# A change to a kernel

A Trainium2 kernel in raw Bass. Each change is traced through the code before it is run; then its result is given, and at the end why.

## The inputs

From the reference program:

~~~python
D_MODEL = 1024
BATCH = 1
SEQ = 256
DEPTH = 2
POOL_WINDOWS = (2, 4, 8, 16)
POOL_GROUPS = len(POOL_WINDOWS)
POOL_GROUP_DIM = D_MODEL // POOL_GROUPS
POOL_WIDTH = POOL_GROUPS * POOL_GROUP_DIM
ATTN_GROUPS = ((128, 1), (512, 4), (2048, 16))
HEADS_PER_GROUP = 4
N_HEADS = HEADS_PER_GROUP * len(ATTN_GROUPS)
HEAD_DIM = D_MODEL // 8
ATTN_WIDTH = N_HEADS * HEAD_DIM
ATTN_OUT = HEADS_PER_GROUP * HEAD_DIM
Q_BLOCK = 64
NEG_INF = -1e30
N_BUCKETS = 32
MAX_DISTANCE = 1024
D_FF = ((8 * D_MODEL // 3 + 255) // 256) * 256
CONV_WIDTH = 3
EPS = 1e-6
SPLITS = [int(s) for s in np.cumsum([POOL_WIDTH, ATTN_WIDTH, ATTN_WIDTH, ATTN_WIDTH, D_MODEL])]
IN_WIDTH = POOL_WIDTH + 3 * ATTN_WIDTH + 2 * D_MODEL
DEPTH_2 = 1
GRID_W = 64
CTX_LEN = 256
HEAD_DIM_2 = D_MODEL // 16
A_HEADS = 4
B_HEADS = 4
C_HEADS = 8
A_WIDTH = A_HEADS * HEAD_DIM_2
B_WIDTH = B_HEADS * HEAD_DIM_2
C_WIDTH = C_HEADS * HEAD_DIM_2
MIX_WIDTH = A_WIDTH + B_WIDTH + C_WIDTH
HGRN_CHUNK = 16
def setup_inputs(seed=0):
    out = dict(first_inputs(seed))
    for name, value in second_inputs(seed + 1).items():
        if name != "x":
            out[name + "_2"] = value
    return out
def setup_inputs(seed=0):
    import zlib
    import numpy as np
    out = dict(_drawn_inputs(seed))
    spreads = {}
    factors = {'pool_scale': 3.872,
     'norm1': 3.139,
     'conv_b': 17.528,
     'rel_bias': 2.947,
     'norm1_gain_2': 7.641,
     'norm2_gain_2': 36.6,
     'b_ada_2': 2.704,
     'hgrn_gn_gain_2': 64.0,
     'rwkv_w_up_2': 32.208,
     'rwkv_a0_2': 8.0,
     'rwkv_kk_scale_2': 64.0,
     'rwkv_k_a_2': 8.0,
     'rwkv_ln_gain_2': 64.0,
     'rwkv_ln_bias_2': 64.0,
     'na_q_gain_2': 64.0,
     'na_k_gain_2': 64.0,
     'na_rpb_2': 64.0,
     'b_router_group_2': 51.848,
     'b_router_expert_2': 64.0,
     'norm2': 5.626,
     'ctx_2': 3.043,
     'c_ctx_2': 4.304,
     'rwkv_w0_2': 8.0}
    for name, (base, spread) in spreads.items():
        noise = np.random.default_rng([zlib.crc32(name.encode()), seed]).standard_normal(out[name].shape)
        drawn = base * np.exp(spread * noise) if base else spread * noise
        out[name] = jnp.asarray(drawn.astype(out[name].dtype))
    for name, factor in factors.items():
        out[name] = (out[name] * factor).astype(out[name].dtype)
    return out
~~~

## The kernel

This version passes the check below. Parts that the changes do not touch are left out, as marked.

~~~python
from contextlib import ExitStack
import numpy as np
import concourse.bass as bass
from concourse import mybir
F32 = mybir.dt.float32
U32 = mybir.dt.uint32
ALU = mybir.AluOpType
ACT = mybir.ActivationFunctionType
AX_X = mybir.AxisListType.X
P = 128
D = 1024
KT = D // P
S = 256
# ... lines 14 to 18 left out
BLOCK = 4096
# ... lines 20 to 29 left out
AW = N_HEADS * HD
# ... lines 31 to 40 left out
    jobs = [("x1", j, "dve") for j in range(4)]
# ... lines 42 to 119 left out
def first_constants():
    hot = np.zeros((N_BUCKETS + 1, NG, 512), np.float32)
    for g, (window, dilation) in enumerate(GROUPS):
# ... lines 123 to 126 left out
        for i, x in enumerate(d.tolist()):
# ... lines 128 to 131 left out
    for g, w in enumerate(POOL_WINDOWS):
# ... lines 133 to 138 left out
CTX = 256
T2 = S + CTX
# ... lines 141 to 153 left out
CH = 64
NCH = T2 // CH
# ... lines 156 to 165 left out
    VEC2[_name] = (_r, _n)
    _r += _n
N_VEC2 = _r
# ... lines 169 to 175 stand in the diff
AREAS2 = (48, 6832, 17664, 23744, 27840)
IN_CHANNELS = {("aq", 0): (0, (0, P)), ("ff", 0): (2, (0,)), ("ff", 1): (2, (P,)), ("fb", 0): (3, (0,)), ("fb", 1): (3, (P,)),
               ("cq", 0): (5, (0, P)), ("cq", 1): (6, (0, P)), ("ck", 0): (7, (0,)), ("ck", 1): (7, (P,)),
# ... lines 179 to 187 left out
SPLIT_BEHIND = {("aq", 0): 3, ("ag", 0): 4, ("ff", 1): 5, ("fb", 1): 6, ("ai", 1): 7, ("cq", 0): 8, ("ck", 0): 9, ("ck", 1): 10,
                ("cv", 1): 11, ("b", 0): 13, ("b", 2): 14, ("b", 4): 15}
def step_chunks(i):
# ... lines 191 to 202 stand in the diff
def mixer_steps():
    steps = [("proj", job) for job in (("aq", 0), ("ag", 0), ("ff", 0), ("ff", 1), ("fb", 0), ("fb", 1), ("ai", 0), ("ai", 1),
                                       ("cq", 0), ("cq", 1))]
    steps += [("carry", 0), ("diag", 0)]
    beside = [("ck", j) for j in range(4)] + [("cv", j) for j in range(3)]
# ... lines 208 to 216 stand in the diff
        if step == "proj" and g in SPLIT_BEHIND:
            with_splits.append(("split", SPLIT_BEHIND[g]))
            if g == ("fb", 1):
                with_splits.append(("carry_in", 0))
        if step == "hsum":
            with_splits.append(("split", 12))
    steps = with_splits
    i = 0
    for n, group_step in enumerate(GROUP_STEPS):
        steps.append(("group", group_step))
        if group_step in PREPARE:
# ... lines 228 to 233 stand in the diff
    assert i == NA_STEPS
# ... lines 235 to 243 stand in the diff
        return [("wz", g, "act"), ("az", g, "act")]
    if stage == "products":
        return [("LH", g, "act"), ("LT", g, "act"), ("L1", g, "act"), ("tk", g, "act"), ("ta", g, "act"), ("tkk", g, "act"),
                ("M2T", g, "dve"), ("NN", g, "dve")]
    if stage == "G":
        return [("W2", g, "act"), ("G", g, "act")]
    if stage == "H":
        return [("HN", g, "act"), ("H", g, "act"), ("PH", g, "dve")]
    if stage == "Psi":
        return [("PS", g, "act"), ("GT", g, "act")]
    n = int(stage[-1])
    if stage[0] == "M":
# ... lines 256 to 259 left out
def second_plan():
    jobs = [("vec", 0, "dve")]
    jobs += [("xc", j, "dve") for j in range(4)] + [("xl", j, "dve") for j in range(4)]
    for step, g in MIXER_STEPS:
        if step == "proj":
            jobs.append(g + ("dve" if g[0] == "b" else "act",))
# ... lines 266 to 272 left out
            jobs += [("cross", j, "act") for j in range(2)]
        elif step == "hsum":
            jobs += [("ho", t, "act") for t in range(2)]
# ... lines 276 to 282 stand in the diff
            jobs += [("kn", j, "dve") for j in range(2)]
        elif step == "vtok":
            jobs += [("vt", j, "act") for j in range(2)] + [("vh", 0, "act")]
        elif step == "near":
# ... lines 287 to 289 left out
            elif part_of == 1 and p:
                jobs.append(("no", p - 1, "dve"))
            elif part_of == 5:
                jobs += [("nt", 2 * p + i, "act") for i in range(2)]
        elif step == "group":
            jobs += group_jobs(*g)
    jobs.append(("mt", 0, "act"))
# ... lines 297 to 306 left out
JOB2 = {(name, j): n for n, (name, j, _) in enumerate(JOBS2)}
# ... lines 308 to 311 left out
def taken_order():
    order = list(EMPTIED_ORDER)
    for p in range(NA_PAIRS):
        late = ("ns", 2 * p + 1, "dve")
        order.remove(late)
        at = MIXER_STEPS.index(("near", NA_PARTS * p + 1))
        behind = [job for step, g in MIXER_STEPS[:at] if step == "group" for job in group_jobs(*g)]
# ... lines 319 to 323 left out
QUADS = ("vt", "ta", "tkk", "LT", "L1", "M2T", "T1", "XU", "W2", "G", "H", "PH", "PS")
def second_banks():
    order = [job[:2] for job in EMPTIED_ORDER if job[0] != "wout"]
    for j, after in enumerate((("st", 4), ("st", 5), ("y", 0), ("y", 0))):
        order.insert(order.index(after) + 1 + (j == 3), ("wout", j))
    bank, earlier, n = {}, {}, 0
    emptied_at = {job[:2]: at for at, job in enumerate(taken_order())}
    last, taken_at = [None] * 8, [-1] * 8
    tail = False
    for job in order:
        own = 1
        if job == ("mt", 0):
# ... lines 336 to 344 left out
        elif job[0] in QUADS:
# ... lines 346 to 400 left out
class Area:
    pass
# ... lines 403 to 410 left out
def build(nc, d, out):
    ctx = ExitStack()
    with ctx:
# ... lines 414 to 423 left out
        wring = sb("wring", [P, SLOTS, BLOCK])
# ... lines 425 to 427 left out
        ident = sb("ident", [P, P])
# ... lines 429 to 447 left out
        at = [0]
        def part(*shape):
            n = int(np.prod(shape))
            v = R[:, at[0]:at[0] + n]
            at[0] += n
            if len(shape) == 1:
                return v
            names = "abcd"[:len(shape)]
            return v.rearrange(f"p ({' '.join(names)}) -> p {' '.join(names)}", **dict(zip(names, shape)))
# ... lines 457 to 470 left out
        vtok = part(ST, AW)
# ... lines 472 to 485 left out
        at[0] = logit_at
# ... lines 487 to 591 left out
        at[0] = 0
# ... lines 593 to 616 left out
        st = part(80)
# ... lines 618 to 622 left out
        pB_r, pB_k, pB_v = part(2, S), part(2, T2), part(2, T2)
        ctxb = R[:, at[0] - 2 * S - 4 * T2:at[0] - 2 * S - 4 * T2 + ST * D].rearrange("p (t n) -> p t n", t=ST)
        pB_w, pB_a, pB_g = part(T2), part(T2), part(S)
# ... lines 626 to 628 left out
        assert x_area <= mark and x_area - 896 - 7 * RPB_C >= x_area - 2 * S - 4 * T2 - 2 * T2 - S + ST * D
        mixflat = mixtok[:, :, :].rearrange("p t n -> p (t n)")
        normf, vrows = mixflat[:, 0:D], mixflat[:, D:D + P]
        cq, ck, cv = part(4, S), part(4, T2), part(4, 512)
# ... lines 633 to 637 left out
        spread_of = attn_c[0:8, P + 2 * S + 78:P + 2 * S + 78 + 4 * P]
# ... lines 639 to 642 left out
        fF, kF, fB, kB = part(2, T2), part(2, T2), part(2, T2), part(2, T2)
# ... lines 644 to 647 left out
        hT = part(KT, T2)
# ... lines 649 to 653 left out
        assert at[0] <= R_SIZE - BLOCK, at[0]
        assert (e_area, route_area, f_area, n_area - KT * T2, n_area) == AREAS2, (e_area, route_area, f_area, n_area - KT * T2, n_area)
        def raw2(n, ring):
            o, width = (n % 2) * (BLOCK // 2), IN2[n][1]
# ... lines 658 to 663 left out
        nL = mixtok[:, :, A_W:A_W + T2]
# ... lines 665 to 667 left out
        ring_at = [2 * BLOCK]
        def ring_part(*shape):
            n = int(np.prod(shape))
            v = wring[:, :, :].rearrange("p s n -> p (s n)")[:, ring_at[0]:ring_at[0] + n]
            ring_at[0] += n
            if len(shape) == 1:
                return v
            names = "abcd"[:len(shape)]
            return v.rearrange(f"p ({' '.join(names)}) -> p {' '.join(names)}", **dict(zip(names, shape)))
        XS, XP = ring_part(2, S), ring_part(2, S)
        Qd, Kd = ring_part(2, 2, S), ring_part(2, 2, S)
        Ksum = ring_part(2, S)
        AT, ATx = ring_part(2, ST, 2, P), ring_part(2, 2, 2, P)
        kcT, hst = ring_part(2, ST, A_W), ring_part(2, 2, P)
# ... lines 682 to 703 stand in the diff
        kk_sq = (ring_part(T2), ring_part(T2))
# ... lines 705 to 714 stand in the diff
        at[0] = R_SIZE - BLOCK
        ahead = [Area(), Area()]
        w = ahead[0]
        w.sw, w.aa, w.cc, w.tmp1, w.kap, w.kh, w.alp = part(T2), part(T2), part(T2), part(T2), part(T2), part(T2), part(T2)
        w.tmp2, w.dend = part(S), st[:, 32:40]
        w = ahead[1]
        w.tmp2, w.dend = part(S), st[:, 0:8]
        assert at[0] <= R_SIZE
        w.sw, w.aa, w.cc, w.tmp1 = (states[:, 2 * i:2 * i + 2, :, :].rearrange("p a g t -> p (a g t)") for i in range(4))
        w.kap, w.kh, w.alp = (x.rearrange("p c t -> p (c t)") for x in (Psi[:, 2, :, :], Psi[:, 3, :, :], PhiT[:, 2, :, :]))
        def inputs_of(g):
            return (work if g < 2 else ahead)[g % 2]
        at[0] = x_area
        yb, ysq, nSA, bo, gg = part(8, 64), part(8, 64), part(4, LCH, 64), part(8), part(8, 64)
        assert at[0] <= r_area
        at[0] = route_area
# ... lines 731 to 740 left out
        ring_more = [R[:, R_SIZE - (i + 1) * BLOCK:R_SIZE - i * BLOCK] for i in range(more)]
        assert at[0] <= R_SIZE - (more - 1) * BLOCK, (at[0], "router")
        h2T = part(KT, S)
        assert at[0] <= x_area
        at[0] = turn_area
# ... lines 746 to 755 left out
        assert at[0] <= R_SIZE - more * BLOCK, (at[0], "experts")
# ... lines 757 to 760 left out
        full2, moe_full, moe_used = sem("full2"), sem("moe_full"), sem("moe_used")
# ... lines 762 to 770 left out
        dve_emptied2 = sem("dve_emptied2")
# ... lines 772 to 789 left out
        def wait_emptied2(eng, job):
            who, n = EMPTIED2[job]
            eng.wait_ge(act_emptied2 if who == "act" else dve_emptied2, n)
# ... lines 793 to 816 left out
        def mod_col(c, part_of, k):
            m = VEC2["mod"][0] + 16 * c + 8 * part_of + k
            return cols2[:, m:m + 1]
# ... lines 820 to 828 stand in the diff
        @block.sync
        def _(sp):
            def source(l, name, j):
# ... lines 832 to 1049 left out
        def _(pe):
# ... lines 1051 to 1064 left out
            def keep_clock(b, left, right, n):
                for _ in range(n):
                    pe.matmul(b, left, right, start=True, stop=True)
# ... lines 1068 to 1080 left out
            for l in range(DEPTH):
# ... lines 1082 to 1212 left out
                for i in range(N_DOWN):
                    if l == DEPTH - 1 and i == 3:
                        wait_emptied(pe, l, ("up", FT - 1))
                        pe.wait_ge(vec_in, 16 * N_VEC2_DMA)
                        pe.transpose(bank2("vec", 0)[:, 0:N_VEC2], vrows[0:N_VEC2, :], ident[0:N_VEC2, 0:N_VEC2]).then_inc(full2, 1)
# ... lines 1218 to 1233 left out
            def fill(name, j):
                n = JOB2[(name, j)]
                assert n == done2[0], (name, j, JOBS2[done2[0]])
                done2[0] += 1
                return open_bank(name, j)
            def open_bank(name, j):
                for job in EARLIER2[(name, j)]:
                    wait_emptied2(pe, job)
                return pair2(name, j) if name in QUADS else bank2(name, j)
# ... lines 1243 to 1274 left out
            def turn4(name, j, src):
                b = fill(name, j)
                for kk_ in range(2):
                    for t in range(ST):
                        mm = pe.transpose(b[:, kk_ * S + t * P:kk_ * S + t * P + P], src(2 * j + kk_, t), ident[:, :])
# ... lines 1280 to 1288 left out
            def to_parity(b, lhs, rhs):
                for n in range(NCH // 2):
# ... lines 1291 to 1296 left out
            def to_heads(b, *terms):
                for n in range(NCH // 2):
                    for i, (lhs, rhs) in enumerate(terms):
# ... lines 1300 to 1312 left out
            def level(name, j, parts):
                b = [fill(name, j + par) for par in range(2)]
                for i, (q_of, k_of, pr, ts, tq) in enumerate(parts):
# ... lines 1316 to 1321 left out
            idn = lambda q, c: ident[q, q]
# ... lines 1323 to 1325 left out
            every, lat = range(NCH), range(LCH)
            def group_step(stage, g):
                dr, pr = g // 2, g % 2
                w, x = work[pr], inputs_of(g)
                if stage == "gates":
                    q = slice(64 * dr, 64 * dr + 64)
                    b = fill("wz", g)
                    pe.matmul(b[:, :], wup[q, pr * P:(pr + 1) * P], pB_w[q, :], start=True, stop=True).then_inc(full2, 1)
# ... lines 1334 to 1341 stand in the diff
                    b = fill("LT", g)
                    to_parity(b, ck_(x.alp), ck_(x.kap)).then_inc(full2, 1)
                    b = fill("L1", g)
                    to_parity(b, ck_(x.kap), ck_(x.alp)).then_inc(full2, 1)
                    b = fill("tk", g)
                    heads64(b, every, ck_(x.kap), idn, out=by_halves).then_inc(full2, 1)
                    for name, src in (("ta", x.alp), ("tkk", x.kh)):
# ... lines 1349 to 1351 left out
                    to_parity(b, ck_(x.kh), ck_(x.kap)).then_inc(full2, 1)
                    b = fill("NN", g)
                    rg = rh[:, g, :]
                    heads64(b, lat, ck_(x.alp), ck_(rg))
                    heads64(b, lat, ck_(x.kh), ck_(rg), out=lambda c: c + LCH).then_inc(full2, 1)
                elif stage == "G":
# ... lines 1358 to 1362 left out
                    to_parity(b, hh_(w.XT), hh_(w.kapt)).then_inc(full2, 1)
                elif stage == "H":
# ... lines 1365 to 1371 left out
                    to_heads(b, (w.G, w.alpt)).then_inc(full2, 1)
                elif stage == "Psi":
                    wait_emptied2(pe, ("H", g))
                    b = fill("PS", g)
                    to_heads(b, (w.kht, vtk[:, pr, :, :]), (w.alpt, w.Hfull)).then_inc(full2, 1)
                    b = fill("GT", g)
                    heads64(b, lat, hh_(w.kapt), hh_(w.XT)).then_inc(full2, 1)
                elif stage[0] == "M":
                    n = int(stage[-1])
# ... lines 1381 to 1385 left out
                    to_heads(b, (w.LT, w.X)).then_inc(full2, 1)
                else:
                    n = int(stage[-1])
# ... lines 1389 to 1423 left out
            for step, g in MIXER_STEPS:
                if step == "proj":
                    project(*g)
                elif step == "carry":
                    pe.wait_ge(kc_ready, 2)
                    for dr in range(2):
                        b = fill("kcT", dr)
                        for t in range(ST):
                            for pr in range(2):
                                mm = pe.transpose(b[:, t * A_W + pr * P:t * A_W + (pr + 1) * P],
                                                  Kd[:, dr, pr, t * P:(t + 1) * P], ident[:, :])
# ... lines 1435 to 1475 left out
                elif step == "qsum":
                    pe.wait_ge(late_in, 32)
                    pe.wait_ge(nsq_ready, 2)
                    for j, (src, width) in enumerate(((nrot, S), (nsq, T2))):
                        b = fill("qs", j)
                        for i in range(4):
                            mm = pe.matmul(b[0:8, 0:width], halves[:, 6 - 2 * i:14 - 2 * i], src[:, i, :], start=i == 0, stop=i == 3)
                        mm.then_inc(full2, 1)
# ... lines 1484 to 1498 stand in the diff
                        pe.wait_ge(late_in, 64)
                    src = (cq, cq, ck, ck)[g]
                    b = fill("rope", g)
# ... lines 1502 to 1504 left out
                elif step == "knorm":
                    pe.wait_ge(kksq_ready, 1)
                    for pr in range(2):
# ... lines 1508 to 1514 stand in the diff
                    b = fill("vh", 0)
                    for pr in range(2):
                        mm = heads64(b, lat, lambda q, c: pB_v[q, pr, 64 * c:64 * c + 64], idn, out=lambda c: LCH * pr + c)
# ... lines 1518 to 1524 stand in the diff
                    group_step(*g)
            pe.wait_ge(mixa_ready, 1)
            turn4("mt", 0, lambda k, t: mixtok[:, t, k * P:(k + 1) * P])
# ... lines 1528 to 1532 left out
            def gate_out():
                pe.wait_ge(th_ready, 2)
                b = fill("gg", 0)
                for pr in range(2):
                    for c in lat:
                        for hd in range(2):
                            q = slice(64 * hd, 64 * hd + 64)
                            o = 64 * (LCH * pr + c)
                            mm = pe.matmul(b[q, o:o + 64], pB_g[:, 64 * c:64 * c + 64],
                                           gup[:, (2 * pr + hd) * 64:(2 * pr + hd) * 64 + 64], start=True, stop=True)
                mm.then_inc(full2, 1)
            def bonus():
                pe.wait_ge(bonus_in, 1)
                b = fill("bon", 0)
                for pr in range(2):
                    for c in lat:
                        for hd in range(2):
                            q = slice(64 * hd, 64 * hd + 64)
                            o = LCH * pr + c
                            mm = pe.matmul(b[q, o:o + 1], ksum[q, pr, 64 * c:64 * c + 64], ones_blk[q, 64 * hd:64 * hd + 1],
                                           start=True, stop=True)
                mm.then_inc(full2, 1)
            def y_out(b, pr, first):
                for c in lat:
                    for hd in range(2):
                        q = slice(64 * hd, 64 * hd + 64)
                        o = b[q, 64 * (LCH * pr + c):64 * (LCH * pr + c) + 64]
                        for dr in range(2):
# ... lines 1561 to 1565 left out
                            else:
                                pe.matmul(o, rh[q, g, 64 * c:64 * c + 64], states[q, i, g, :], start=False, stop=False,
# ... lines 1568 to 1571 left out
            for i in range(1, 7):
# ... lines 1573 to 1583 left out
                elif i == 3:
                    y_bank = open_bank("y", 0)
                    y_out(y_bank, 0, True)
                elif i == 4:
                    wait_emptied2(pe, ("mt", 0))
# ... lines 1589 to 1739 left out
        def _(act_eng):
            a = act_eng
            a.dma_start(ident[:, :], d["c_ident"]).then_inc(ident_in, 16)
# ... lines 1743 to 1934 left out
            def take(job, dst, func=ACT.Copy, scale=1.0, n=512, split=None):
                b = full_bank(job)
                if job[0] in QUADS:
                    dst = dst.rearrange("p (b n) t -> p b (n t)", b=2)
                else:
                    b = b[:, 0:n]
                    if split:
                        b = b.rearrange("p (c s) -> p c s", c=split)
                a.activation(dst, b, func, scale=scale).then_inc(act_emptied2, 1)
# ... lines 1944 to 1948 left out
            def project(name, j):
                if name == "aq":
                    take((name, j), aq[:, :, :], split=2)
# ... lines 1952 to 1956 left out
                elif name == "ai":
                    take((name, j), ai[:, 2 * j:2 * j + 2, :], split=2)
                elif name == "ag":
                    take((name, j), ag[:, :, :], ACT.Silu, split=2)
                elif name == "cq":
                    take((name, j), cq[:, 2 * j:2 * j + 2, :], split=2)
                elif name == "cv":
                    t, c = 2 * (j % 2), slice((j // 2) * 256, (j // 2 + 1) * 256)
                    take((name, j), cv[:, t:t + 2, c], split=2)
# ... lines 1966 to 1970 left out
                else:
                    take((name, j), ck[:, j, :])
            def near(i):
# ... lines 1974 to 1985 left out
                elif part_of == 5:
                    for hd in range(2):
                        if p and hd == 0:
                            wait_full2(a, ("no", p - 1))
                        take(("nt", 2 * p + hd), nPT[:, hd, :, :], split=4)
            def exponentials(g, second):
                x = inputs_of(g)
                a.wait_ge(exp_in, 2 * g + 1 + second)
                if second:
                    a.activation(x.kap, x.kap, ACT.Exp, scale=-DECAY).then_inc(exp_out, 1)
                else:
                    c = VEC2["rwkv_k_a_2"][0] + g % 2
                    a.activation(x.tmp1, x.aa, ACT.Identity, scale=cols2[:, c:c + 1], bias=kam[:, g % 2:g % 2 + 1])
                    a.activation(x.tmp2[:, 0:S], x.cc[:, 0:S], ACT.Exp, scale=-DECAY)
                    a.activation(x.alp, x.cc, ACT.Exp, scale=DECAY)
                    a.activation(x.dend, x.cc[:, (CH - 1 if g < 2 else 0)::CH], ACT.Exp, scale=-DECAY).then_inc(exp_out, 1)
            def group_step(stage, g):
                dr, pr = g // 2, g % 2
                w = work[pr]
                if stage == "gates":
                    x = inputs_of(g)
                    for name, dst, vec in (("wz", x.sw, "rwkv_w0_2"), ("az", x.aa, "rwkv_a0_2")):
                        c = VEC2[vec][0] + g
                        b = full_bank((name, g))
                        a.activation(dst, b, ACT.Sigmoid, bias=cols2[:, c:c + 1]).then_inc(act_emptied2, 1)
# ... lines 2011 to 2019 stand in the diff
                    take(("L1", g), w.X[:, :, :], scale=-1.0)
                    take(("tk", g), w.kapt[:, :, :], split=NCH)
                    take(("ta", g), w.alpt[:, :, :])
                    take(("tkk", g), w.kht[:, :, :])
                elif stage == "G":
                    take(("W2", g), w.W2[:, :, :], split=NCH)
                    take(("G", g), w.G[:, :, :], split=NCH)
                elif stage == "H":
                    take(("HN", g), Hn[:, g, :, :], n=S, scale=-1.0, split=LCH)
                    take(("H", g), w.Hfull[:, :, :], scale=-1.0)
                elif stage == "Psi":
                    take(("PS", g), Psi[:, g, :, :], split=NCH)
                    take(("GT", g), GT[:, g, :, :], n=S, split=LCH)
                elif stage[0] == "M":
                    take(("T1", 8 * g + int(stage[-1])), w.T1[:, :, :], split=NCH)
            for step, g in MIXER_STEPS:
                if step == "proj":
# ... lines 2037 to 2042 left out
                elif step == "carry":
                    for j in range(2):
                        take(("kcT", j), kcT[:, j, :, :], split=2)
# ... lines 2046 to 2057 left out
                elif step == "cross":
                    for j in range(2):
                        take(("cross", j), ATx[:, j, :, :, :].rearrange("p d r s -> p (d r) s"), split=4)
                elif step == "hsum":
                    for t in range(2):
                        take(("ho", t), ho[:, t, :], n=A_W)
# ... lines 2064 to 2066 left out
                    a.activation(nrot[:, :, :], cq[:, :, :], ACT.Square).then_inc(nsq_ready, 1)
                    a.activation(nsq[:, :, :], ck[:, :, :], ACT.Square).then_inc(nsq_ready, 1)
# ... lines 2069 to 2071 left out
                elif step == "qsum":
                    wait_emptied2(a, ("qs", 1))
                    a.activation(nst[0:8, :, :], nst[0:8, :, :], ACT.Sqrt).then_inc(nroot_ready, 1)
                elif step == "knorm":
                    a.wait_ge(kn_ready, 1)
                    a.activation(kk_sq[0], kk_sq[0], ACT.Sqrt)
                    a.activation(kk_sq[1], kk_sq[1], ACT.Sqrt).then_inc(kroot_ready, 1)
                elif step == "vtok":
                    for pr in range(2):
# ... lines 2081 to 2087 stand in the diff
                elif step == "group":
                    group_step(*g)
                elif step == "prepare" and g[1] in (1, 2):
                    exponentials(g[0], g[1] - 1)
            take(("mt", 0), mixT[:, 0:2, :], split=2)
            take(("gg", 0), gg[:, :, :], split=8)
            take(("bon", 0), bo, n=8)
            take(("y", 0), yb[:, :, :], split=8)
# ... lines 2096 to 2100 left out
            take(("bT", 0), mixT[:, 2:4, :], split=2)
            a.dma_start(moe_c, d["c2_moe"][:, 0:2 * P + S // SLOTS_E]).then_inc(moe_c_in, 16)
            a.dma_start(slot_no, d["c2_moe"][:, 2 * P + S // SLOTS_E:]).then_inc(moe_c_in, 16)
            for j in range(4):
# ... lines 2105 to 2109 left out
                take(("hx", j), h2T[:, 4 * half:4 * half + 4, t * P:(t + 1) * P], split=4)
# ... lines 2111 to 2142 left out
        def _(v):
# ... lines 2144 to 2481 left out
            def near_logits(p, hd):
# ... lines 2483 to 2491 left out
                v.tensor_scalar(L[:, S:T2], b[:, S:T2], H2 ** -0.5, None, ALU.mult).then_inc(dve_emptied2, 1)
# ... lines 2493 to 2507 left out
            def mask(m, dr, n=NCH):
                return rw_mask[:, 2 * dr + m:2 * dr + m + 1, :].broadcast_to([P, n, 64])
            def merge(n, dr):
                return rw_merge[:, 6 * dr + n:6 * dr + n + 1, :].broadcast_to([P, NCH, 64])
            def merge4(n, dr):
                return rw_merge[:, 6 * dr + n:6 * dr + n + 1, :].unsqueeze(1).broadcast_to([P, 2, NCH // 2, 64])
            def mask4(m, dr):
                return rw_mask[:, 2 * dr + m:2 * dr + m + 1, :].unsqueeze(1).broadcast_to([P, 2, NCH // 2, 64])
# ... lines 2516 to 2522 left out
            idb = id64.unsqueeze(1).broadcast_to([P, NCH, 64])
            def prepare(g, piece):
                dr, pr, x = g // 2, g % 2, inputs_of(g)
                if piece == 0:
                    wait_emptied2(v, ("az", g))
                    rm = reset[:, dr, :]
                    if dr == 0:
                        v.tensor_tensor_scan(x.cc, rm, x.sw, 0.0, ALU.mult, ALU.add).then_inc(exp_in, 1)
                    else:
                        v.tensor_tensor_scan(x.cc[:, ::-1], rm[:, ::-1], x.sw[:, ::-1], 0.0, ALU.mult, ALU.add)\
                            .then_inc(exp_in, 1)
                    v.wait_ge(exp_in, 2 * g + 1)
                elif piece == 1:
                    v.tensor_tensor(x.kap, x.cc, x.sw, ALU.subtract).then_inc(exp_in, 1)
                elif piece == 2:
                    v.wait_ge(exp_out, 2 * g + 1)
                    chain(v.tensor_tensor(x.tmp1, x.tmp1, pB_k[:, pr, :], ALU.mult))
                    chain(v.tensor_tensor(x.aa, x.aa, kunit[:, pr, :], ALU.mult))
                elif piece == 3:
                    if dr == 0:
                        chain(v.tensor_copy(ksum[:, pr, :], x.tmp1[:, 0:S]))
                    else:
                        chain(v.tensor_tensor(ksum[:, pr, :], ksum[:, pr, :], x.tmp1[:, 0:S], ALU.add))
                    chain(v.tensor_tensor(x.kh, x.tmp1, x.alp, ALU.mult))
                    chain(v.tensor_tensor(x.alp, x.aa, x.alp, ALU.mult))
                elif piece == 4:
                    chain(v.tensor_tensor(rh[:, g, :], pB_r[:, pr, :], x.tmp2[:, 0:S], ALU.mult))
                    v.wait_ge(exp_out, 2 * g + 2)
                    chain(v.tensor_tensor(x.kap, x.kap, kunit[:, pr, :], ALU.mult))
                else:
                    v.tensor_tensor(work[pr].ends, idb, x.dend.unsqueeze(2).broadcast_to([P, NCH, 64]), ALU.mult)\
                        .then_inc(group_ready, 1)
# ... lines 2555 to 2571 stand in the diff
                    v.copy_predicated(w.X[:, :, :], merge(0, 1 - dr), idb).then_inc(inverse_begun, 1)
                    v.tensor_tensor(h4(w.M2T), b4(("M2T", g)), mask4(0, dr), ALU.mult).then_inc(dve_emptied2, 1)
                    if g == 0:
# ... lines 2575 to 2577 left out
                elif stage == "H":
# ... lines 2579 to 2581 left out
                elif stage[0] == "X":
                    n = int(stage[-1])
# ... lines 2584 to 2586 left out
            for step, g in MIXER_STEPS:
                if step == "proj" and g[0] == "b":
# ... lines 2589 to 2591 left out
                elif step == "carry_in":
# ... lines 2593 to 2599 left out
                    for pr in range(2):
                        chain(v.tensor_tensor_scan(XS[:, pr, 0:CTX - 1][:, ::-1], fF[:, pr, S + 1:T2][:, ::-1],
                                                   zeros[:, 0:CTX - 1], 1.0, ALU.mult, ALU.add))
                        chain(v.tensor_tensor_scan(XP[:, pr, 1:CTX], fB[:, pr, S:T2 - 1], zeros[:, 0:CTX - 1], 1.0,
                                                   ALU.mult, ALU.add))
                    v.tensor_tensor(Kd[:, 0, :, :], kF[:, :, S:T2], XS[:, :, :], ALU.mult).then_inc(kc_ready, 1)
                    v.tensor_tensor(Kd[:, 1, :, :], kB[:, :, S:T2], XP[:, :, :], ALU.mult).then_inc(kc_ready, 1)
# ... lines 2607 to 2645 left out
                elif step == "qsum":
                    for j, dst in enumerate((nst[0:8, 0, :], nst[0:8, 1:3, :].rearrange("p a s -> p (a s)"))):
# ... lines 2648 to 2650 left out
                    v.reciprocal(nst[0:8, :, :], nst[0:8, :, :]).then_inc(nrec_ready, 1)
                elif step == "ksq":
                    for pr in range(2):
                        chain(v.tensor_scalar(kunit[:, pr, :], pB_k[:, pr, :], col("rwkv_kk_scale_2", pr), None, ALU.mult))
                        ins = v.tensor_tensor(kk_sq[pr], kunit[:, pr, :], kunit[:, pr, :], ALU.mult)
                        if pr == 0:
# ... lines 2657 to 2667 stand in the diff
                    b = full_bank(("rope", g)).rearrange("p (i s) -> p i s", i=2)
                    if g == 0:
                        v.wait_ge(late_in, 64)
# ... lines 2671 to 2673 left out
                    wait_emptied2(v, ("rope", g))
                    if g == 3:
                        v.memset(st[:, 63:64], 0.0).then_inc(qk_turned, 1)
                elif step == "knorm":
# ... lines 2678 to 2681 left out
                elif step == "kunit":
# ... lines 2683 to 2685 left out
                    chain(v.tensor_tensor(kunit[:, g, :], kunit[:, g, :], t_, ALU.mult))
                elif step == "early":
# ... lines 2688 to 2700 left out
                elif step == "group":
                    group_step(*g)
                elif step == "prepare":
                    prepare(*g)
            v.wait_ge(rc_ready, 1)
            for pr in range(2):
                chain(v.scalar_tensor_tensor(ksum[:, pr, :], ksum[:, pr, :], col("rwkv_r_k_2", pr), pB_r[:, pr, :],
# ... lines 2708 to 2973 left out
~~~

## The check

Each version is built for the chip and then run in the instruction-level simulator with its race detector on. The run must end, and the outputs must be finite and agree with the reference within bounds. A version can fail by a data race, a semaphore race, a deadlock, NaN or inf, wrong values, a read of memory that it has not written, or a refusal by the build. The simulator fills memory that was never written with NaN and refuses most reads of bytes that still belong to an earlier tile. The race detector takes semaphore waits and drains, with what follows from them, as order. Queue order serves between TensorE's matmuls and transposes, except in the row-tile case below; on another engine it does not order a compute instruction's write after an earlier compute instruction's read, whatever the distance. It also counts as data races, when nothing orders them, two engines on one PSUM bank and 32-partition quadrant, reads included; two matmuls from different row tiles of one tiling mode into one bank and quadrant; and two Pool instructions in which different Q7 cores both read or both write the same 16 partitions, the cores being counted from each operand's start partition. A wait on an engine's compute instruction covers its earlier compute instructions. Most reads of SBUF or PSUM bytes last written under another tensor's name are refused, padding included.

## Change 1, to the kernel above

~~~diff
--- before.py
+++ after.py
@@ -169,7 +169,7 @@
 N_VEC2_DMA = 17
 BACK = (4, 7, 2, 3)
 IN2 = [(0, 256), (1024, 256), (256, 256), (512, 256), (768, 256), (2432, 256), (2688, 256), (2944, 256), (3200, 256),
-       (3456, 256), (3712, 256), (1280, 256), (1536, 256), (1792, 256), (2048, 256), (2304, 128)]
+       (3456, 256), (3712, 256), (1280, 256), (1536, 256), (2048, 256), (1792, 256), (2304, 128)]
 BLOCKS2 = [("w_out_2", 512 * j, 512) for j in range(2)]
 N_BASE_DMA, N_EARLY_DMA, N_MOD_DMA = 13, 3, 2
 EXPERT_ORDER = (4, 2, 3, 5, 6, 7, 8, 0, 9, 1, 10, 11)
@@ -191,12 +191,11 @@
     f = (4 + i) if i < 4 else i - 4
     b = (7 - i) if i < 4 else 7 - i
     return f, b
-GROUP_STAGES = ("gates", "products", "MX1", "XMX1", "MX2", "XMX2", "MX3", "XMX3", "MX4", "XMX4", "MX5", "XMX5",
+GROUP_STAGES = ("products", "MX1", "XMX1", "MX2", "XMX2", "MX3", "XMX3", "MX4", "XMX4", "MX5", "XMX5",
                 "G", "H", "Psi")
-GROUP_STEPS = [("gates", g) for g in range(4)]
-GROUP_STEPS += [(stage, 2 * dr + pr) for dr in range(2) for stage in GROUP_STAGES[1:] for pr in range(2)]
+GROUP_STEPS = [(stage, 2 * dr + pr) for dr in range(2) for stage in GROUP_STAGES for pr in range(2)]
 PREP_PIECES = 5
-PREPARE = {(stage, 1): (2 + n // PREP_PIECES, n % PREP_PIECES) for n, stage in enumerate(GROUP_STAGES[2:12])}
+PREPARE = {(stage, 1): (2 + n // PREP_PIECES, n % PREP_PIECES) for n, stage in enumerate(GROUP_STAGES[1:11])}
 assert len(PREPARE) == 2 * PREP_PIECES
 PREPARE[("Psi", 0)] = (2, PREP_PIECES)
 PREPARE[("Psi", 1)] = (3, PREP_PIECES)
@@ -208,9 +207,13 @@
     for n in range(len(LEVELS)):
         steps += [("level", n), ("proj", beside[n])]
     steps += [("cross", 0), ("proj", ("cv", 3)), ("hsum", 0), ("proj", ("b", 0)), ("hout", 0)]
-    steps += [("proj", ("b", 1)), ("qsum", 0), ("proj", ("b", 2)), ("ksq", 0), ("proj", ("b", 3)), ("early", 0), ("proj", ("b", 4)),
-              ("qnorm", 0), ("knorm", 0), ("kunit", 0), ("kunit", 1), ("proj", ("b", 5)), ("rope", 0), ("rope", 1), ("vtok", 0),
-              ("proj", ("b", 6)), ("tanh", 0), ("proj", ("b", 7)), ("bstart", 0)]
+    steps += [("proj", ("b", 1)), ("qsum", 0), ("proj", ("b", 2)), ("ksq", 0), ("proj", ("b", 3)), ("early", 0), ("qnorm", 0),
+              ("proj", ("b", 4)), ("tanh", 0), ("qnorm", 1), ("knorm", 0), ("kunit", 0), ("kunit", 1), ("proj", ("b", 5)),
+              ("bstart", 0), ("group", ("gates", 0)), ("group", ("gates", 1))]
+    steps += [("prepare", at) for at in ((0, 0), (0, 1), (1, 0), (0, 2), (1, 1), (0, 3), (0, 4), (0, 5))]
+    steps += [("proj", ("b", 6)), ("qnorm", 2), ("proj", ("b", 7))]
+    steps += [("prepare", (1, piece)) for piece in (2, 3, 4, 5)]
+    steps += [("group", ("gates", 2)), ("group", ("gates", 3))]
     with_splits = []
     for step, g in steps:
         with_splits.append((step, g))
@@ -228,6 +231,8 @@
             steps.append(("prepare", PREPARE[group_step]))
         if n in ROPES_AT:
             steps.append(("rope", ROPES_AT[n]))
+        if group_step == ("MX2", 1):
+            steps.append(("vtok", 0))
         for _ in range(NEAR_AT[n]):
             steps.append(("near", i))
             i += 1
@@ -235,9 +240,8 @@
     return steps
 NA_PAIRS, NA_PARTS = 8, 6
 NA_STEPS = NA_PAIRS * NA_PARTS + 2
-ROPES_AT = {5: 2, 7: 3}
-NEAR_AT = [int(8 <= n < 32 and n % 2 == 1) if n < 32 else 1 + int(n % 3 == 0) for n in range(len(GROUP_STEPS))]
-NEAR_AT[-4:] = [2, 2, 2, NA_STEPS - 6 - sum(NEAR_AT[:-4])]
+ROPES_AT = {2: 0, 4: 1, 6: 2, 8: 3}
+NEAR_AT = [int(n > 8 and n % 2 == 1) if n < 28 else 1 + int(n % 5 in (0, 3)) for n in range(len(GROUP_STEPS))]
 MIXER_STEPS = mixer_steps()
 def group_jobs(stage, g):
     if stage == "gates":
@@ -276,7 +280,7 @@
         elif step == "qsum":
             jobs += [("qs", j, "dve") for j in range(2)]
         elif step == "qnorm":
-            jobs += [("qn", j, "dve") for j in range(6)]
+            jobs += [("qn", 2 * g + j, "dve") for j in range(2)]
         elif step == "rope":
             jobs.append(("rope", g, "dve"))
         elif step == "knorm":
@@ -682,22 +686,26 @@
         assert ring_at[0] <= SLOTS * BLOCK
         IP, IS = fF[:, :, 0:S], fB[:, :, 0:S]
         ring_at[0] = 2 * BLOCK
-        nsq, nrot, nst = ring_part(4, T2), ring_part(4, S), ring_part(3, S)
-        def group_area(take, decay_end):
-            w = Area()
-            w.sw, w.aa, w.cc, w.tmp1, w.tmp2 = take(T2), take(T2), take(T2), take(T2), take(T2)
-            w.kap, w.alp, w.kh = take(T2), take(T2), take(T2)
-            w.LT, w.mt = take(NCH, 64), take(T2)
-            w.kapt, w.alpt, w.kht = take(NCH, 64), take(NCH, 64), take(NCH, 64)
+        nsq, nrot = ring_part(4, T2), ring_part(4, S)
+        ring_at[0] = 3 * BLOCK
+        nst = ring_part(3, S)
+        work_end = ring_at[0]
+        work = [Area(), Area()]
+        for i, w in enumerate(work):
+            ring_at[0] = 2 * i * BLOCK
+            w.sw, w.aa, w.cc, w.tmp1, w.tmp2 = ring_part(T2), ring_part(T2), ring_part(T2), ring_part(T2), ring_part(T2)
+            w.kap, w.alp, w.kh = ring_part(T2), ring_part(T2), ring_part(T2)
+            w.dend = st[:, 40 + 8 * i:48 + 8 * i]
+        ring_at[0] = BLOCK
+        for w in work:
+            w.LT, w.alpt, w.kht, w.mt = ring_part(NCH, 64), ring_part(NCH, 64), ring_part(NCH, 64), ring_part(T2)
+        ring_at[0] = 3 * BLOCK
+        for w in work:
+            w.kapt = ring_part(NCH, 64)
             w.X, w.XT, w.T1, w.M2T, w.Hfull = (x.rearrange("p (c t) -> p c t", t=64)
                                                for x in (w.mt, w.cc, w.tmp2, w.sw, w.tmp1))
             w.G, w.W2 = w.T1, w.X
             w.ends = w.aa.rearrange("p (c t) -> p c t", t=64)
-            w.dend = decay_end
-            return w
-        work_end = ring_at[0]
-        ring_at[0] = 0
-        work = [group_area(ring_part, st[:, 40:48]), group_area(ring_part, st[:, 48:56])]
         assert ring_at[0] >= work_end
         kunit = ring_part(2, T2)
         nPT = ring_part(2, 4, P)
@@ -705,10 +713,10 @@
         assert ring_at[0] <= SLOTS * BLOCK
         at[0] = r_area
         NN = part(4, 2, LCH, 64)
+        rh = part(4, S)
+        ksum = part(2, S)
         GT = part(4, LCH, 64)
         vtk = part(2, NCH, 64)
-        rh = part(4, S)
-        ksum = part(2, S)
         PhiT, Psi = part(4, NCH, 64), part(4, NCH, 64)
         states = part(NCH, 4, 64)
         assert at[0] <= n_area
@@ -820,9 +828,13 @@
         def shift_parts(j):
             if j == 0:
                 return [(pB_r[:, 0, :], 0, S, 0), (pB_r[:, 1, :], S, S, 1)]
+            if j < 3:
+                return [(pB_k[:, j - 1, :], 0, T2, 1 + j)]
             if j < 5:
-                return [((pB_k, pB_v)[(j - 1) // 2][:, (j - 1) % 2, :], 0, T2, 1 + j)]
-            return [((pB_w, pB_a, pB_g)[j - 5], 0, (T2, T2, S)[j - 5], 1 + j)]
+                return [((pB_w, pB_a)[j - 3], 0, T2, 3 + j)]
+            if j < 7:
+                return [(pB_v[:, j - 5, :], 0, T2, j - 1)]
+            return [(pB_g, 0, S, 8)]
         def w2(half):
             return wring[:, half, :].rearrange("p (k n) -> p k n", k=KT)
         block = ctx.enter_context(nc.Block())
@@ -1334,8 +1346,6 @@
                     b = fill("az", g)
                     pe.matmul(b[:, :], aup[q, pr * P:(pr + 1) * P], pB_a[q, :], start=True, stop=True).then_inc(full2, 1)
                 elif stage == "products":
-                    if g == 0:
-                        keep_clock(open_bank("LH", 0)[:, :], ident[:, :], h[:, 0, 0:512], 6)
                     pe.wait_ge(group_ready, g + 1)
                     b = fill("LH", g)
                     heads64(b, every, ck_(x.alp), ck_(x.kap), out=by_halves).then_inc(full2, 1)
@@ -1484,15 +1494,16 @@
                 elif step == "qnorm":
                     pe.wait_ge(nrec_ready, 1)
                     for j in range(2):
-                        b = fill("qn", j)
-                        for i in range(2):
-                            c = (2 * j + i) * P
-                            mm = pe.matmul(b[:, i * S:(i + 1) * S], spread_of[:, c:c + P], nst[0:8, 0, :], start=True, stop=True)
+                        b = fill("qn", 2 * g + j)
+                        if g == 0:
+                            for i in range(2):
+                                c = (2 * j + i) * P
+                                mm = pe.matmul(b[:, i * S:(i + 1) * S], spread_of[:, c:c + P], nst[0:8, 0, :], start=True, stop=True)
+                        else:
+                            c = (2 * g - 2 + j) * P
+                            mm = pe.matmul(b[:, :], spread_of[:, c:c + P], nst[0:8, 1:3, :].rearrange("p a s -> p (a s)"),
+                                           start=True, stop=True)
                         mm.then_inc(full2, 1)
-                    for j in range(4):
-                        b = fill("qn", 2 + j)
-                        pe.matmul(b[:, :], spread_of[:, j * P:(j + 1) * P], nst[0:8, 1:3, :].rearrange("p a s -> p (a s)"),
-                                  start=True, stop=True).then_inc(full2, 1)
                 elif step == "rope":
                     if g == 0:
                         wait_emptied2(pe, ("qn", 5))
@@ -1508,7 +1519,7 @@
                         b = fill("kn", pr)
                         pe.matmul(b[:, :], ones_blk, kk_sq[pr], start=True, stop=True).then_inc(full2, 1)
                 elif step == "vtok":
-                    wait_emptied2(pe, ("b", 4))
+                    wait_emptied2(pe, ("b", 6))
                     for pr in range(2):
                         b = fill("vt", pr)
                         to_parity(b, lambda q, c: pB_v[q, pr, 64 * c:64 * c + 64], idn).then_inc(full2, 1)
@@ -1518,7 +1529,7 @@
                     mm.then_inc(full2, 1)
                 elif step == "bstart":
                     pe.wait_ge(th_ready, 1)
-                    wait_emptied2(pe, ("b", 6))
+                    wait_emptied2(pe, ("b", 4))
                 elif step == "near":
                     near(g)
                 elif step == "group":
@@ -2011,9 +2022,6 @@
                     if g == 3:
                         wait_emptied2(a, ("b", 7))
                         a.activation(pB_g, pB_g, ACT.Sigmoid).then_inc(th_ready, 1)
-                        for i in range(2):
-                            exponentials(i, 0)
-                            exponentials(i, 1)
                 elif stage == "products":
                     take(("LH", g), w.XT[:, :, :], scale=-1.0, split=NCH)
                     take(("LT", g), w.LT[:, :, :], scale=-1.0)
@@ -2081,7 +2089,7 @@
                         take(("vt", pr), vtk[:, pr, :, :])
                     take(("vh", 0), vtkh.rearrange("p r c t -> p (r c t)"))
                 elif step == "tanh":
-                    wait_emptied2(a, ("b", 5))
+                    wait_emptied2(a, ("b", 3))
                     a.activation(pB_w, pB_w, ACT.Tanh).then_inc(th_ready, 1)
                 elif step == "near":
                     near(g)
@@ -2555,17 +2563,7 @@
             def group_step(stage, g):
                 dr, pr = g // 2, g % 2
                 w = work[pr]
-                if stage == "gates":
-                    if g == 1:
-                        for piece in (0, 1):
-                            prepare(0, piece)
-                        for piece in (0, 1):
-                            prepare(1, piece)
-                        for piece in (2, 3, 4, 5):
-                            prepare(0, piece)
-                        for piece in (2, 3, 4, 5):
-                            prepare(1, piece)
-                elif stage == "products":
+                if stage == "products":
                     wait_emptied2(v, ("LH", g))
                     v.copy_predicated(w.XT[:, :, :], merge(0, dr), idb).then_inc(inverse_begun, 1)
                     wait_emptied2(v, ("L1", g))
@@ -2657,11 +2655,11 @@
                             chain(ins)
                     ins.then_inc(kksq_ready, 1)
                 elif step == "qnorm":
-                    for j in range(6):
+                    for j in (2 * g, 2 * g + 1):
                         x = cq[:, 2 * j:2 * j + 2, :].rearrange("p a s -> p (a s)") if j < 2 else ck[:, j - 2, :]
                         v.scalar_tensor_tensor(x, x, col("na_q_gain_2" if j < 2 else "na_k_gain_2", 0), full_bank(("qn", j)),
                                                ALU.mult, ALU.mult).then_inc(dve_emptied2, 1)
-                    wait_emptied2(v, ("qn", 5))
+                    wait_emptied2(v, ("qn", 2 * g + 1))
                 elif step == "rope":
                     x = (cq, cq, ck, ck)[g][:, 2 * (g % 2):2 * (g % 2) + 2, 0:S]
                     tr = nPT[:, 0, :, :].rearrange("p k s -> p (k s)").rearrange("p (i s) -> p i s", i=2)
~~~

### Trace

1. Diff by hunk.
- `IN2`: entries 13 and 14 swap column starts (2048, 1792).
- `GROUP_STAGES`: drops "gates". `PREPARE` slices `[1:11]`.
- Steps: qnorm splits in three, tanh, bstart and gates move before `("b", 6)`, prepares of groups 0 and 1 become steps, and vtok goes behind `("MX2", 1)`.
- `ROPES_AT`, `NEAR_AT`: new counts. `second_plan`: two qn jobs per qnorm.
- Ring: `work` is relaid over four slots, with `nst` at slot 3.
- R: `rh` and `ksum` move ahead of `GT` and `vtk`.
- `shift_parts`: w/a before v.
- PE: `keep_clock` removed, qnorm by g, vtok waits b6, bstart waits b4.
- ACT: exponentials leave gates, tanh waits b3.
- DVE: prepare calls leave gates, qnorm by g.

2. Does the channel swap match its consumers? Block 13 now starts at 2048 (w and a) and block 14 at 1792 (v). Jobs b3 and b4 write `(pB_w, pB_a)[j - 3]` with index 3+j = 6, 7. Jobs b5 and b6 write `pB_v[:, j - 5, :]` with index j-1 = 4, 5. The old code gave v indices 4, 5 and w/a 6, 7, and g keeps 8, so each channel keeps its vector. The b rows of `IN_CHANNELS` are left out.

3. Do the waits follow the renumbering? Tanh on `pB_w` waits b3, bstart waits b4 for `pB_a`, vtok waits b6 for both v halves, and the sigmoid on `pB_g` still waits b7. `th_ready` goes to 1 at tanh, then 2 at the sigmoid. Each wait names its new producer.

4. Step counts. GROUP_STEPS has 14*2*2 = 56 entries. NEAR_AT gives 10 for n = 9, 11, ..., 27. For n = 28..55 it gives 28, plus 12 with n%5 in (0,3). The sum is 50 = NA_STEPS = 8*6+2, so the assert holds. Ropes come at n = 2, 4, 6, 8. Rope 3 precedes the first near at n = 9, and vtok comes at n = 7, before any H or Psi stage. The slice `[1:11]` is MX1..XMX5, ten stages, so `len(PREPARE) == 10`.

5. Who runs the exponentials now? ACT's loop has `step == "prepare" and g[1] in (1, 2)`, which now also fires for groups 0 and 1. DVE increments `exp_in` at (0,0)=1, (0,1)=2, (1,0)=3, (1,1)=4. ACT runs exponentials(0,0) wanting 1, (0,1) wanting 2, (1,0) wanting 3 and (1,1) wanting 4, and `exp_out` becomes 1, 2, 3, 4 in that order. DVE wants `exp_out` 1 at (0,2), 2 at (0,4), 3 at (1,2) and 4 at (1,4). Could (1,0)'s wait be met without its own increment? It wants 3, and only two increments precede its own, so no. Group 2 starts at 5 as before.

6. Can the engines lock? PE issues b5, bstart, gates 0 and 1, b6. DVE's prepare (0,0) waits for `("az", 0)`, which ACT takes after PE fills it. ACT's exponentials(1,0) comes after it has taken wz1 and az1, both filled before b6. DVE then finishes (0,5) and empties b6. ACT reaches exponentials(1,1) after (1,1), and DVE increments `exp_in` to 4 before b6. `group_ready` is 1 after (0,5) and 2 after (1,5), which is what products wait for. No cycle appears in the printed lines. The bank allocator is partly left out, but it follows the same job order.

7. Ring addresses. `nsq` is 8192..10240, `nrot` 10240..11264, `nst` 12288..13056. work[0]'s eight T2 parts fill 0..4096 and work[1]'s 8192..12288. LT, alpt, kht and mt for both fill 4096..8192, and the two kapt take 12288..13312. `kunit` starts at 13312, `nPT` at 14336 and `kk_sq` at 15360, ending at 16384, the same as the old 2*6656 + 3072. `work_end` is 13056 <= 13312.

8. Is `nst` overwritten before qnorm 2? Gates 0 and 1 write slots 0 and 2 only. `nst` overlaps kapt, first written by `take(("tk", g), ...)` in products, whose full wait covers PE's earlier qn matmuls. That closes it. work[1].sw and aa overwrite `nsq`, whose PE reads in qsum precede the fill of `("wz", 1)`. The new `nst` place also covers the end of `AT` and the head of `ATx`. PE's hsum matmuls are before the fill of qs, which DVE waits for, so those reads are ordered.

9. Does slot 0 still hold weights when gates 0 writes `work[0].sw`, with b6 and b7 unissued? Slots 0 and 1 look like the projection area, as `w2` views one slot as 512 columns per k. A 256-wide block is 2048 words, so four fit in slots 0 and 1. With alternation over four positions, blocks 12 and 13 lie in slot 0 and 14 and 15 in slot 1. b4 is then the last reader of slot 0, and slot 1 is touched only from products on. Under another rotation, block 14 or 15 could lie in slot 0. The lines that place split blocks are left out, so no fault can be claimed here. The early w/a block and the empty slot 1 agree with four positions.

10. R addresses. From r_area: NN to +2048, rh to +3072, ksum to +3584, GT to +4608, vtk to +5632, then PhiT, Psi, states to +11776, total unchanged. n_area is 27840, so r_area <= 16064 and ksum ends by 19648. hT lies at 23744..27840, so writing rh and ksum before b6 and b7 does not touch hT. `ahead[1]`'s PhiT, Psi and states keep their offsets, and gates 3 is filled after b7's matmuls, so ACT's write there follows PE's reads. The lines of the b shift on ACT and DVE are left out.

11. What did the moved steps once stand behind? Rope 0 carries `late_in >= 64` on PE and DVE. It formerly came before gates and prepare, and now comes after. If `reset`, `wup` or `aup` arrive in those DMAs, prepare (0,0) or gates 0 would read too early. Where they are loaded is left out, as are the `early` lines that might wait. This stays an unseen risk.

12. Other reuse. `work[pr].ends` overwrites aa after the chained product that reads it. `dend` uses st[:, 40:56], as before. rope's `nPT` temporary ends with rope 3, before near part 5 writes `nPT`. pB_k and kunit are ready before prepare (0,2). vtkh is written later than before, and its place is left out. The removed `keep_clock` incremented nothing. The new qnorm matmuls have the old shapes, and qn 0..5 are filled and taken in the same order.

13. Weighing. No printed line shows a fault. Counters, step totals, channel mapping and ring overlaps all close. The riskiest new access is ACT's write of `work[0].sw` in slot 0 while b6 and b7 are pending. What closes it is the fill of `("wz", 0)` behind b4, with blocks 14 and 15 expected in slot 1. Next is the lost cover of `late_in`. The forecast is that it passes, and a data race is the likeliest alternative.

Verdict before the run: it passes the check (chance of passing: 73 in 100).

### Result

The version passed the check. It also gave the right result on a Trainium2 chip.

## Why change 1 passed

A near version failed with a data race:

~~~text
RaceCondition: Single-core race (core 0)
WRITE(wring) without proper synchronization with prior op READ(wring) which is PE instruction #7930, but this WRITE is only synchronized with PE instructions through #7904.
Prior Instruction I-9442 :  PE Matmult wait:S[dve_emptied2]>=46 out=[dt.float32@ps_s_set+512:[[1024, 128], [1, 512]]] in=[dt.float32@wring_set+11520:[[16384, 8], [1, 512]], dt.float32@R_set+16894:[[36360, 8], [1, 128]]] start_tensor_calc=True stop_tensor_calc=True tile_size=(32, 128) tile_position=(0, 0)  update:S[full2]++1
[cut]
~~~

From that version to this one:

~~~diff
--- before.py
+++ after.py
@@ -687,5 +687,7 @@
         IP, IS = fF[:, :, 0:S], fB[:, :, 0:S]
         ring_at[0] = 2 * BLOCK
-        nsq, nrot, nst = ring_part(4, T2), ring_part(4, S), ring_part(3, S)
+        nsq, nrot = ring_part(4, T2), ring_part(4, S)
+        ring_at[0] = 3 * BLOCK
+        nst = ring_part(3, S)
         work_end = ring_at[0]
         work = [Area(), Area()]
~~~

The place most easily broken is `nst`. The step list puts `("qnorm", 2)` behind gates 1 and `prepare` (1, 0) and (1, 1), so `nst` must outlive the first writes of `work[1]`.

In the near version `nst` followed `nrot`, at 11264 to 12032. `nst[0:8, 1:3, :]` then starts at 11520 and is 512 wide, which is the `wring_set+11520` operand over 8 partitions in the message. `work[1]` runs from 8192 to 12288, with `alp` at 11264 to 11776 and `kh` at 11776 to 12288, both over those bytes.

The message does not name the writer. It is likely ScalarE's `a.activation(x.alp, x.cc, ACT.Exp, scale=DECAY)` for group 1: its printed waits reach PE's gate matmuls, not those of the third qnorm. DVE takes the qn banks before its own writes to `alp` and `kh`.

`ring_at[0] = 3 * BLOCK` moves `nst` to 12288 to 13056, beyond `work[1]`. It now shares bytes with `kapt`, first written by `take(("tk", g), ...)`, whose full-bank wait stands behind all qn matmuls.

The rule comes from the check: a write on one engine after another engine's read needs a semaphore wait that covers the read. The Trainium skill agrees that engines synchronize only through semaphores. This version also gave the right result on a chip.

The trace in hindsight. The forecast was right. Steps 7 and 8 decided it: `work[1]` ends at 12288 where `nst` begins, and `kapt` is written only in products. One detail of step 1 is false: only gates 0 and 1 move before `("b", 6)`, while gates 2 and 3 stand behind `("b", 7)`, as step 10 says of gates 3. The forecast does not rest on it.

Step 8 answered its question with gates alone; the writes that raced in the near version likely come from the exponentials, which step 7's range covers. Step 13 ranked `work[0].sw` as riskiest, and the run shows `nst` was a real danger too.

Step 9 guessed the rotation of the split blocks. Steps 2, 6, 10, 11 and 12 each left something to unprinted lines: `IN_CHANNELS`, the allocator, the b shift, `late_in` and `vtkh`. The pass settles that none of these makes the check fail here.

To carry over. When steps are moved so that a buffer's last reader comes after another phase has begun, compute the buffer's range against every part that phase writes, the exponentials' outputs included, and find a wait covering each overlap.
